# A change to a kernel

A Trainium2 kernel in Tile. Each change is traced through the code before it is run; then its result is given, and at the end why.

## The inputs

From the reference program:

~~~python
D_MODEL = 1024
BATCH = 1
SEQ = 512
DEPTH = 1
CHUNK = 64
N_HEADS_A = 4
HEAD_DIM_A = 64
WIDTH_A = N_HEADS_A * 2 * HEAD_DIM_A
Q_BLOCK = 128
N_HEADS_B = 8
HEAD_DIM_B = 64
WIDTH_B = N_HEADS_B * HEAD_DIM_B
N_PREV_CHUNKS = 8
REL_CLIP = 128
IN_COLS = 3 * WIDTH_A + 3 * WIDTH_B + 2 * D_MODEL
N_EXPERTS = 32
TOP_K = 4
D_FF = 1024
SWIGLU_ALPHA = 1.702
SWIGLU_LIMIT = 7.0
EXPERT_BLOCK = 128
DEEPNORM_ALPHA = (2 * DEPTH) ** 0.25
DEEPNORM_BETA = (8 * DEPTH) ** -0.25
LN_EPS = 1e-5
HEAD_DIM = D_MODEL // 16
NSA_HEADS = 6
NSA_KV_GROUPS = 2
NSA_HPG = NSA_HEADS // NSA_KV_GROUPS
CMP_BLOCK = 32
CMP_STRIDE = 16
CMP_HIDDEN = 2 * HEAD_DIM
SLC_BLOCK = 64
SLC_TOPN = 16
WINDOW = 512
NSA_QBLOCK = 64
FORCE_BONUS = 1000.0
NEG_BIG = -1e30
LB_FLOOR = 1e-30
SB_HEADS = 4
SB_QBLOCK = 128
HG_HEADS = 6
HG_KDIM = HEAD_DIM
HG_VDIM = HEAD_DIM
HG_CHUNK = 64
NUM_BUCKETS = 32
MAX_DISTANCE = 128
D_NSA = NSA_HEADS * HEAD_DIM
D_KV = NSA_KV_GROUPS * HEAD_DIM
D_SB = SB_HEADS * HEAD_DIM
def setup_inputs(seed=0):
    out = dict(first_inputs(seed))
    for name, value in second_inputs(seed + 1).items():
        if name != "x":
            out[name + "_2"] = value
    return out
def setup_inputs(seed=0):
    import zlib
    import numpy as np
    out = dict(_drawn_inputs(seed))
    spreads = {}
    factors = {'b_gate': 8.0,
     'lambda_q1': 24.477,
     'lambda_k1': 3.869,
     'lambda_q2': 4.906,
     'lambda_k2': 6.718,
     'subln_w': 5.452,
     'rel_bias': 8.0,
     'w_branch_b': 3.459,
     'b_router': 8.0,
     'b_exp_in': 8.0,
     'b_exp_out': 8.0,
     'cmp_pos_2': 8.0,
     'w_ck1_2': 5.547,
     'w_ck2_2': 5.529,
     'hg_norm_w_2': 5.943,
     'rel_bias_2': 5.089,
     'ln_b_2': 2.667}
    for name, (base, spread) in spreads.items():
        noise = np.random.default_rng([zlib.crc32(name.encode()), seed]).standard_normal(out[name].shape)
        drawn = base * np.exp(spread * noise) if base else spread * noise
        out[name] = jnp.asarray(drawn.astype(out[name].dtype))
    for name, factor in factors.items():
        out[name] = (out[name] * factor).astype(out[name].dtype)
    return out
~~~

## The kernel

This version passes the check below. Parts that the changes do not touch are left out, as marked.

~~~python
from contextlib import ExitStack, contextmanager
import numpy as np
import concourse.bacc as bacc
import concourse.bass as bass
import concourse.mybir as mybir
import concourse.tile as tile
from concourse._compat import with_exitstack
from concourse.bass_utils import run_bass_kernel_spmd
F32 = mybir.dt.float32
FR = mybir.dt.float32r
BF = mybir.dt.bfloat16
I32 = mybir.dt.int32
U32 = mybir.dt.uint32
AF = mybir.ActivationFunctionType
OP = mybir.AluOpType
AX = mybir.AxisListType
NEG = -1.0e30
ALPHA = 2.0 ** 0.25
NS, NH = 17, 10
LL = 4, 3
CE = 24
LP = 1
SM = 4
XO = "g0123"
MA, ME, MP, MV = 8, 14, 24, 34
HO, HI = 6, 3
W2 = 25
L2 = 1, 1
WC = 3
PV = (0,)
YS = ()
QT = "S"
MB = 0
SE = 12
PG = ()
FI = -1
RP = 1
HP = 50
F1, F2, F3 = "svpbqc", "h", "z"
WS, WN, WZ = 34, 78, 50
ZO = 3, 0, 1, 4, 2
FL, FS, FB = 9, 2, 0
AE = 29
RQ, LQ, S2 = 0, 0, 1
PO = (0, 1, 8, 12)
HK = (4, 5)
GE = 2
NL = "aAzZxyvw"
CH = "zZ"
P2 = 0
PB = 0
LE = 1
PS = (3,)
HF = 160
GX = 10
OL, OS, OL2, OS2, OE = 1, 1, 6, 0, 20
PK = [(k, i) for k in range(3) for i in range(4) if k < 2 or i]
GMAX = 7.0 * (1.0 + float(np.tanh(7.0 * 0.851)))
def f(ap):
    return ap.bitcast(F32)
def mix_in(main, fill, nm, nf):
    i = j = 0
    for _ in main:
        i += 1
        while j * nm < i * nf:
            j += 1
            if next(fill, 1):
                break
    for _ in fill:
        pass
def weave(*gs):
    gs = [[0.0, 1.0 / n, g] for g, n in gs]
    while gs:
        x = min(gs, key=lambda x: x[0])
        x[0] += x[1]
        if next(x[2], 1):
            gs.remove(x)
        else:
            yield
class K:
    def __init__(self, tc, ctx, a, out, dbg):
        self.tc, self.nc, self.a, self.out, self.dbg = tc, tc.nc, a, out, dbg
        E = ctx.enter_context
        self.const = E(tc.tile_pool(name="const", bufs=1))
        self.S = E(tc.tile_pool(name="S", bufs=NS))
        self.W = E(tc.tile_pool(name="W", bufs=2))
        self.P = E(tc.tile_pool(name="P", bufs=2, space=bass.MemoryType.PSUM))
        self.D = E(tc.tile_pool(name="D", bufs=1, space=bass.MemoryType.DRAM))
        self.n = self.nsc = 0
        self.ws_init()
    def uid(self, s):
        self.n += 1
        return f"{s}_{self.n}"
    def slot(self, shape, dt=FR, name="s", tag=None):
        small = tag == "H" if tag else int(np.prod(shape[1:])) <= 1024
        return self.S.tile(shape, dt, name=self.uid(name), tag="H" if small else "S", bufs=NH if small else NS)
    def ps(self, shape, tag, bufs):
        return self.P.tile(shape, F32, name=self.uid(tag), tag=tag, bufs=bufs)
    def mm(self, shape=(128, 512)):
        return self.ps(list(shape), "mm", 4)
    def tp(self, shape=(128, 4, 128)):
        return self.ps(list(shape), "tp", 2)
    def sc(self, shape=(128, 512)):
        return self.ps(list(shape), "sc", 2)
    def scm(self):
        self.nsc += 1
        return self.mm() if SM and self.nsc % SM == 0 else self.sc()
    def w(self, shape, dt, tag, bufs=2):
        return self.W.tile(shape, dt, name=self.uid(tag), tag=tag, bufs=bufs)
    def mm3(self, out, l, r, start, stop, **kw):
        (lh, ll), (rh, rl) = l, r
        mm = self.nc.tensor.matmul
        mm(out, lh, rh, start=start, stop=False, **kw)
        mm(out, lh, rl, start=False, stop=False, **kw)
        return mm(out, ll, rh, start=False, stop=stop, **kw)
    def mm3s(self, ops, start, stop):
        for x, y in ((0, 0), (0, 1), (1, 0)):
            for out, l, r in ops:
                self.nc.tensor.matmul(out, l[x], r[y], start=start and x == y, stop=stop and x == 1)
    def split(self, src, hi, lo, scale=1.0, eng=None):
        nc = self.nc
        h = nc.scalar.activation(hi, src, AF.Copy, scale=scale)
        if scale == 1.0:
            l = (eng or nc.vector).tensor_tensor(lo, src, f(hi), op=OP.subtract)
        else:
            l = nc.vector.scalar_tensor_tensor(lo, src, scale, f(hi), op0=OP.mult, op1=OP.subtract)
        return h, l
    @contextmanager
    def behind(self, *ins):
        here = self.nc.cur_bb.bb.instructions
        with ExitStack() as st:
            for i in ins:
                if i is not None and any(x is i.ins for x in here):
                    st.enter_context(self.tc.issue_after(i.ins))
            yield
    def ws_init(self):
        self.plan, self.raws, self.ready = [], [], []
        self.ws_ld = self.ws_sp = self.ws_used = 0
        self.last_hi = self.last_lo = None
        self.look_l, self.look_s = 2, 1
        self.ws_cap = self.moe_at = 1 << 30
    def ws_add(self, shape, *pieces, joint=False, extra=False):
        self.plan.append((shape, pieces, joint, extra))
    def ws_cols(self, w, c0, n):
        w3 = w.rearrange("(k p) c -> p k c", p=128)[:, :, c0:c0 + n]
        self.ws_add([128, w3.shape[1], n], (lambda r: r, w3))
    def ws_wide(self, w, c0):
        w3 = w.rearrange("(k p) c -> p k c", p=128)
        for x in range(2):
            self.ws_add([128, 4, 512], (lambda r: r, w3[:, 4 * x:4 * x + 4, c0:c0 + 512]))
    def mm_wide(self, ps, l, w, c=0, n=512):
        for k in range(8):
            self.mm3(ps, l(k), (w[k // 4][0][:, k % 4, c:c + n], w[k // 4][1][:, k % 4, c:c + n]), k == 0, k == 7)
# ... lines 154 to 176 left out
    def ws_get(self):
        i = self.ws_used
        self.ws_used += 1
        self.ws_pump(i + 1 + self.look_s + self.look_l, i + 1 + self.look_s)
        r = self.ready[i]
        self.ready[i] = None
        return r
    def gb(self, g, b):
        t = self.slot([128, 2, 1024], F32, "gb")
        for i, n in enumerate((g, b)):
            ap = self.a[n]
            self.nc.sync.dma_start(t[:, i, :], bass.AP(tensor=ap.tensor, offset=ap.offset, ap=[[0, 128], [1, 1024]]))
        return t[:, 0, :], t[:, 1, :]
    def consts(self):
        nc, c = self.nc, self.const
        t = self.w([128, 512], I32, "s")
        nc.gpsimd.iota(t[:, :128], pattern=[[1, 128]], base=0, channel_multiplier=-1)
        self.ident = c.tile([128, 128], F32, name="ident")
        nc.vector.tensor_scalar(self.ident, t[:, :128], 0.0, None, op0=OP.is_equal)
        self.ones = c.tile([128, 128], F32, name="ones")
        nc.vector.memset(self.ones, 1.0)
        self.eps = c.tile([128, 1], F32, name="eps")
        nc.vector.memset(self.eps, 1e-5)
        self.mhalf = c.tile([128, 8], F32, name="mhalf")
        nc.vector.memset(self.mhalf, -0.5)
    def dists(self):
        nc = self.nc
        self.dist = self.slot([128, 512], F32, "dist")
        t2 = self.w([128, 512], I32, "s")
        nc.gpsimd.iota(t2, pattern=[[1, 512]], base=-384, channel_multiplier=-1)
        nc.scalar.activation(self.dist, t2, AF.Abs)
# ... lines 208 to 226 left out
        for i, sl in enumerate(sls):
# ... lines 228 to 230 left out
    def transp(self, src, i, hi, lo):
        nc = self.nc
        for g in range(2):
            tp = self.tp()
            for k in range(4):
                nc.tensor.transpose(tp[:, k, :], src[:, (4 * g + k) * 128:(4 * g + k + 1) * 128], self.ident)
            self.split(tp, hi[g][:, :, i * 128:(i + 1) * 128], lo[g][:, :, i * 128:(i + 1) * 128])
    def block1(self):
# ... lines 239 to 242 left out
        xT = [xs[i // 2][:, i % 2, :] for i in range(4)]
# ... lines 244 to 251 left out
        def gate_cols(n):
            jj, t, x = n // 4, n // 2 % 2, n % 2
            self.ws_cols(w_in, 3072 + t * 1024 + jj * 256 + 128 * x, 128)
# ... lines 255 to 281 left out
        hd = self.D.tile([512, 1024], F32, name="hd")
# ... lines 283 to 290 left out
        def proj_t(ps, w, c):
            for k in range(8):
                self.mm3(ps, (w[0][:, k, c:c + 128], w[1][:, k, c:c + 128]), rt(k), k == 0, k == 7)
                yield
# ... lines 295 to 328 left out
        def scores(qk, i, biases):
            kl = (i + 1) * 128
            sc = [self.sc() for _ in range(2)]
            q = slice(i * 128, i * 128 + 128)
            ps = [slice(0, 64), slice(64, 128)]
            self.mm3s([(sc[s][:, :kl], (qk[p, 0, 0, q], qk[p, 0, 1, q]), (qk[p, 1, 0, :kl], qk[p, 1, 1, :kl]))
                       for s, p in enumerate(ps)], True, True)
            return [self.softmax_exp(sc[s], kl, biases[s][:, 512 - kl:]) for s in range(2)]
# ... lines 337 to 345 left out
            def finish(i, p0):
                self.pT(p0, i, aT[:, i, :])
                yield
                self.pv(o, i, lambda kt: vt[:, kt, vc], aT[:, i, :])
# ... lines 350 to 388 left out
            def finish(i, ps):
                for s, p0 in enumerate(ps):
                    self.pT(p0, i, aTs[s][:, i, :])
                yield
                self.pv2(o, i, lambda s, kt: vt[:, kt, vc[s]], lambda s: aTs[s][:, i, :])
                yield
                yield
# ... lines 396 to 411 left out
        def gate(n):
            jj, t, x = n // 4, n // 2 % 2, n % 2
            if n % 4 == 0:
                gts[jj] = self.slot([128, 2, 2, 512], F32, "gt")
            ps = self.mm()
            yield from proj_t(ps, self.ws_get(), 0)
            j = 8 * t + 2 * jj + x
            nc.scalar.activation(gts[jj][:, t, x, :], ps, AF.Tanh, scale=0.5, bias=hbg[:, j:j + 1])
        mTh = [self.slot([128, 4, 512], FR, "mTh") for _ in range(2)]
        mTl = [self.slot([128, 4, 512], FR, "mTl") for _ in range(2)]
        def branch(hf):
            for q in range(4):
# ... lines 424 to 428 left out
                for t in range(2):
                    ps = self.mm()
                    for k in range(4):
                        cs = slice(q % 2 * 128, q % 2 * 128 + 128)
                        self.mm3(ps, (wts[t][0][:, k, cs], wts[t][1][:, k, cs]),
                                 (outT[t][0][k], outT[t][1][k]), k == 0, k == 3)
# ... lines 435 to 440 left out
        def fill(u):
            if u < 7:
                yield from unit_proj(u + 1)
            for n in range(u, GX if u == 7 else u + 1):
                yield from gate(n)
        first = unit_proj(0)
        for i in range(4):
            h = self.slot([128, 1024], F32, "h4")
            with tc.high_priority(HP):
                self.ln(xT[i], g, b, h, "p", LP)
                self.transp(h, i, hTh, hTl)
            if i == FI:
# ... lines 453 to 460 left out
        lam4 = self.slot([128, 4, 64], F32, "lam4")
        for j, n in enumerate(("lambda_q1", "lambda_k1", "lambda_q2", "lambda_k2")):
            nc.scalar.dma_start(lam4[:, j, :], bass.AP(tensor=a[n].tensor, offset=a[n].offset, ap=[[0, 128], [1, 64]]))
        sub = c.tile([128, 1], F32, name="sub")
        nc.scalar.dma_start(sub, a["subln_w"].rearrange("(p o) -> p o", o=1))
        bgate = c.tile([128, 16], F32, name="bgate")
        nc.scalar.dma_start(bgate, a["b_gate"])
        lamj = self.w([128, 512], F32, "s")[:, :64]
        lams = c.tile([128, 4], F32, name="lams")
# ... lines 470 to 473 left out
        nlam = c.tile([128, 1], F32, name="nlam")
        nc.vector.scalar_tensor_tensor(nlam, lams[:, 1:2], -0.2, lams[:, 0:1], op0=OP.add, op1=OP.subtract)
        nc.vector.tensor_scalar(sub, sub, 0.8, None, op0=OP.mult)
        hbg = c.tile([128, 16], F32, name="hbg")
        nc.vector.tensor_scalar(hbg, bgate, 0.5, None, op0=OP.mult)
        for u in range(8):
            if u == 2:
                rbd = self.D.tile([128, 8, 384], F32, name="rbd")
                nrb0 = c.tile([128, 8], F32, name="nrb0")
                for hf in range(2):
                    rb = self.slot([128, 4, 384], F32, "rb")
                    nc.scalar.dma_start(rb[:, :, 127:384],
                                        bass.AP(tensor=a["rel_bias"].tensor, offset=a["rel_bias"].offset + hf * 4 * 257,
                                                ap=[[0, 128], [257, 4], [1, 257]]))
                    nc.vector.tensor_copy(rb[:, :, 0:127], rb[:, :, 127:128].to_broadcast([128, 4, 127]))
                    nc.vector.tensor_scalar(rb, rb, -1.0, None, op0=OP.mult)
                    nc.gpsimd.dma_start(rbd[:, 4 * hf:4 * hf + 4, :], rb)
# ... lines 491 to 518 left out
        h1d = self.D.tile([512, 1024], F32, name="h1d")
        self.h1d = h1d
        def sink(i, h1):
            if not S2:
                yield
            tk = slice(128 * i, 128 * i + 128)
            nc.scalar.dma_start(h1d[tk, :], h1)
            if self.dbg == "h1":
                nc.sync.dma_start(self.out[tk, :], h1)
            self.route_t(i, h1)
            if S2:
                yield
            self.route(i)
# ... lines 532 to 536 left out
        def w_in(e):
            for k in range(8):
                n = 1024 if e == 0 and k in HK else 2048
                for c in range(0, 2048, n):
                    self.ws_add([128, n], (lambda r: r, a["w_exp_in"][e, k * 128:(k + 1) * 128, c:c + n]),
                                extra=n == 1024)
        def w_out(e):
            for k in range(4):
                self.ws_add([128, 2, 1024], (lambda r: r, a["w_exp_out"][e, k * 256:(k + 1) * 256, :]
                                             .rearrange("(p k) c -> p k c", k=2)))
# ... lines 547 to 553 left out
    def moe_consts(self):
# ... lines 555 to 557 left out
        self.br = c.tile([128, 32], F32, name="br")
        ap = a["b_router"]
        nc.scalar.dma_start(self.br, bass.AP(tensor=ap.tensor, offset=ap.offset, ap=[[0, 128], [1, 32]]))
        it = self.w([128, 512], I32, "s")
        nc.gpsimd.iota(it[:, :128], pattern=[[1, 128]], base=1, channel_multiplier=0)
        self.iota1 = c.tile([128, 128], F32, name="iota1")
        nc.vector.tensor_copy(self.iota1, it[:, :128])
        self.iota32 = c.tile([128, 32], F32, name="iota32")
        nc.vector.tensor_scalar(self.iota32, self.iota1[:, :32], -1.0, None, op0=OP.add)
        it = self.w([128, 512], I32, "s")
        nc.gpsimd.iota(it[:, :128], pattern=[[1, 128]], base=0, channel_multiplier=-1)
        self.tri = c.tile([128, 128], BF, name="tri")
        nc.vector.tensor_scalar(self.tri, it[:, :128], 0.0, None, op0=OP.is_gt)
        self.onesb = c.tile([128, 128], BF, name="onesb")
        nc.vector.memset(self.onesb, 1.0)
        self.pidx = c.tile([128, 1], F32, name="pidx")
        nc.vector.tensor_scalar(self.pidx, it[:, 0:1], -1.0, None, op0=OP.mult)
        self.pbig = c.tile([128, 1], F32, name="pbig")
        nc.vector.tensor_scalar(self.pbig, self.pidx, 4096.0, None, op0=OP.add)
        self.pidx1 = c.tile([128, 1], F32, name="pidx1")
        nc.vector.tensor_scalar(self.pidx1, self.pidx, 1.0, None, op0=OP.add)
        e64 = c.tile([128, 32], FR, name="e64")
        nc.gpsimd.memset(f(e64), 0.0)
        for i in range(2):
            sl = slice(32 * i, 32 * i + 32)
            nc.vector.tensor_copy(e64[sl, :], self.ident[sl, sl])
        self.e64 = e64
        self.selb = c.tile([128, 4, 32], BF, name="selb")
        self.posm = c.tile([128, 4, 32], F32, name="posm")
        self.V = c.tile([128, 4, 32, 6], BF, name="V")
        for i in range(4):
            nc.vector.memset(self.V[:, i, :, 1], 128.0 * i - 4096.0)
        self.m6 = c.tile([128, 6], F32, name="m6")
        nc.vector.memset(self.m6, 1.0)
        nc.vector.memset(self.m6[:, 3:4], 0.0)
        self.gate_in, self.hx = {}, {}
        self.G = c.tile([128, 4, 32], F32, name="G")
        self.ybuf = self.D.tile([2048, 1024], F32, name="ybuf")
        self.identb = c.tile([128, 128], BF, name="identb")
        nc.vector.tensor_copy(self.identb, self.ident)
    def oh4(self, ixf):
        oh = self.w([128, 4, 32], F32, "oh4", 1)
        self.nc.vector.tensor_tensor(oh, self.iota32[:, None, :].to_broadcast([128, 4, 32]),
                                     ixf[:, :, None].to_broadcast([128, 4, 32]), op=OP.is_equal)
        return oh
    def route_t(self, i, h1):
        nc = self.nc
        hx = self.hx[i] = self.slot([128, 8, 128], F32, "hx")
        for g in range(2):
            tp = self.tp()
            for k in range(4):
                nc.tensor.transpose(tp[:, k, :], h1[:, (4 * g + k) * 128:(4 * g + k + 1) * 128], self.ident)
            nc.scalar.copy(hx[:, 4 * g:4 * g + 4, :], tp)
    def route(self, i):
        nc, hx = self.nc, self.hx.pop(i)
        ps = self.sc()
# ... lines 614 to 624 left out
        sel = self.w([128, 32], F32, "sel")
        nc.vector.tensor_reduce(out=sel, in_=oh.rearrange("p j e -> p e j"), axis=AX.X, op=OP.add)
        nc.vector.tensor_copy(self.selb[:, i, :], sel)
        pp = self.sc()
# ... lines 629 to 631 left out
        cs = self.w([128, 32], F32, "cs")
        nc.vector.tensor_tensor_scan(cs, sel, self.iota32[:, 0:1].to_broadcast([128, 32]), 0.0, op0=OP.add, op1=OP.add)
        nc.vector.tensor_scalar(self.V[:, i, :, 2], cs, -1.0, 512.0, op0=OP.add, op1=OP.mult)
        nc.vector.tensor_scalar(self.V[:, i, :, 0], self.posm[:, i, :], -1.0, self.pidx1, op0=OP.mult, op1=OP.add)
        self.gate_in[i] = mx, ixf
    def gates_of(self, i):
        nc = self.nc
        mx, ixf = self.gate_in.pop(i)
        nm = self.w([128, 1], F32, "nm")
        nc.vector.tensor_scalar(nm, mx[:, 0:1], -1.0, None, op0=OP.mult)
        g4 = self.w([128, 4], F32, "g4")
        sm = self.w([128, 1], F32, "gsm")
        nc.scalar.activation(g4, mx[:, 0:4], AF.Exp, bias=nm, accum_out=sm)
        nc.vector.reciprocal(sm, sm)
        nc.vector.tensor_scalar(g4, g4, sm, None, op0=OP.mult)
        oh = self.oh4(ixf)
        nc.vector.tensor_tensor(oh, oh, g4[:, :, None].to_broadcast([128, 4, 32]), op=OP.mult)
        nc.vector.tensor_reduce(out=self.G[:, i, :], in_=oh.rearrange("p j e -> p e j"), axis=AX.X, op=OP.add)
        self.split3(self.G[:, i, :], self.V[:, i, :, 3:6])
    def split3(self, src, dst):
        nc = self.nc
        r = self.w([128, 32], F32, "sp3")[:, :src.shape[1]]
        nc.vector.tensor_copy(dst[:, :, 0], src)
        nc.vector.tensor_tensor(r, src, dst[:, :, 0], op=OP.subtract)
        nc.vector.tensor_copy(dst[:, :, 1], r)
        nc.vector.tensor_tensor(dst[:, :, 2], r, dst[:, :, 1], op=OP.subtract)
    def moe_bias(self):
        nc, a = self.nc, self.a
        self.bin = self.slot([128, 2048], FR, "bin")
        nc.gpsimd.memset(f(self.bin[64:128, :]), 0.0)
        for c in range(2):
            sl = slice(1024 * c, 1024 * c + 1024)
            raw = self.slot([64, 1024], F32, "braw")
            for i in range(2):
                nc.gpsimd.dma_start(raw[32 * i:32 * i + 32, :], a["b_exp_in"][:, sl])
            nc.scalar.activation(self.bin[:64, sl], raw, AF.Copy)
            nc.vector.tensor_tensor(raw[32:64, :], raw[32:64, :], f(self.bin[32:64, sl]), op=OP.subtract)
            nc.scalar.activation(self.bin[32:64, sl], raw[32:64, :], AF.Copy)
    def moe_xg(self):
        xg = self.slot([128, 2, 1024], F32, "xg")
        self.xg = [xg[:, i, :] for i in range(2)]
        for x in self.xg:
            self.nc.gpsimd.memset(x, 0.0)
    def plane_zero(self):
        nc = self.nc
        z = self.slot([128, 1024], F32, "z0")
        nc.gpsimd.memset(z, 0.0)
        for i in range(4):
            nc.scalar.dma_start(self.ybuf[1536 + 128 * i:1664 + 128 * i, :], z)
    def acc_load(self):
        nc = self.nc
        self.acc = [self.slot([128, 2, 1024], F32, "acc") for _ in range(2)]
        bout = self.slot([32, 1024], F32, "bout")
        nc.gpsimd.dma_start(bout, self.a["b_exp_out"])
        for i in range(4):
            nc.gpsimd.dma_start(self.acc[i // 2][:, i % 2, :], self.h1d[128 * i:128 * i + 128, :])
        return bout
    def acc_bias(self, bout):
        nc = self.nc
        for i in range(4):
# ... lines 692 to 695 left out
            for n in range(2):
                pb = self.sc()
                nsl = slice(512 * n, 512 * n + 512)
                nc.tensor.matmul(pb, gT, bout[:, nsl], start=True, stop=True)
                av = self.acc[i // 2][:, i % 2, nsl]
                nc.vector.scalar_tensor_tensor(av, av, ALPHA, pb, op0=OP.mult, op1=OP.add)
    def onehot(self, e):
        oh = self.w([128, 4, 128], BF, "oh", 1)
        self.nc.vector.tensor_tensor(oh, self.iota1[:, None, :].to_broadcast([128, 4, 128]),
                                     self.posm[:, :, e:e + 1].to_broadcast([128, 4, 128]), op=OP.is_equal)
        return oh
    def moe_index(self, e, gates=True):
        oh, V = self.onehot(e), [self.V[:, i, e, :] for i in range(4)]
        if not gates:
            return self.slots_of(oh, V), None
        nc = self.nc
        ps = self.tp()
# ... lines 713 to 719 left out
    def slots_of(self, oh, V):
        nc = self.nc
        ps = self.tp()
        for i in range(4):
            nc.tensor.matmul(ps[:, 0, :3], oh[:, i, :], V[i][:, 0:3], start=i == 0, stop=i == 3)
        ixf = self.w([128, 2], F32, "sxf")
        nc.vector.tensor_reduce(out=ixf[:, 1:2], in_=ps[:, 0, 0:3], axis=AX.X, op=OP.add)
        nc.vector.tensor_reduce(out=ixf[:, 0:1], in_=ps[:, 0, 0:2], axis=AX.X, op=OP.add)
        ix = self.w([128, 2], I32, "sx", 6)
        nc.vector.tensor_scalar(ix, ixf, self.pbig, None, op0=OP.add)
        return ix.bitcast(U32)
    def gates_at(self, oh, V):
        nc = self.nc
        ps = self.tp()
        for i in range(4):
            nc.tensor.matmul(ps[:, 0, :3], oh[:, i, :], V[i][:, 3:6], start=i == 0, stop=i == 3)
        g = self.w([128, 1], F32, "sg", 4)
        nc.vector.tensor_reduce(out=g, in_=ps[:, 0, 0:3], axis=AX.X, op=OP.add)
        return g
    def moe_gather(self, e, ix):
        nc = self.nc
        xg = self.xg[e % 2]
        nc.gpsimd.indirect_dma_start(out=xg, out_offset=None, in_=self.h1d[:, :],
                                     in_offset=bass.IndirectOffsetOnAxis(ap=ix[:, 0:1], axis=0),
                                     bounds_check=511, oob_is_err=False)
        return xg
    def t128(self, src, scale=1.0):
        xT = [self.slot([128, 8, 128], FR, "xT") for _ in range(2)]
        for _ in self.t128_in(xT, src, scale):
            pass
        return xT
    def t128_in(self, xT, src, scale=1.0, pairs=False):
        nc = self.nc
        for g in range(2):
            tp = self.tp()
            for k in range(4):
                c0 = k // 2 * 256 + k % 2
                nc.tensor.transpose(tp[:, k, :], src[g][:, c0:c0 + 255:2] if pairs else src[g][:, k * 128:(k + 1) * 128],
                                    self.ident)
            ks = slice(4 * g, 4 * g + 4)
            self.split(tp, xT[0][:, ks, :], xT[1][:, ks, :], scale)
            yield
    def moe_h(self, xT, ones, brow, get, hb=None, beside=None):
        nc = self.nc
        hb = hb or [self.mm() for _ in range(4)]
        for n in range(4):
            nc.tensor.matmul(hb[n], ones, brow[:, n * 512:(n + 1) * 512], start=True, stop=False)
        k = n = 0
        while k < 8:
            wh, wl = get()
            for c in range(0, wh.shape[1], 512):
                at = self.mm3(hb[n], (xT[0][:, k, :], xT[1][:, k, :]), (wh[:, c:c + 512], wl[:, c:c + 512]), False, k == 7)
                k, n = k + n // 3, (n + 1) % 4
                if beside and n == 0 and k < 8:
                    with self.tc.issue_after(at.ins):
                        next(beside, 0)
        for _ in beside or ():
            pass
        return hb
    def swiglu(self, hb):
        nc = self.nc
        r = []
        for n in range(2):
            t = self.w([128, 512], F32, "s", 2)
            u = self.w([128, 512], F32, "p", 4)
            with self.behind(self.last_hi):
                nc.scalar.activation(t, hb[n], AF.Tanh, scale=0.851)
                nc.scalar.activation(u, hb[2 + n], AF.Identity, bias=1.0)
            nc.vector.scalar_tensor_tensor(t, t, 1.0, hb[n], op0=OP.add, op1=OP.mult)
            nc.vector.tensor_scalar(u, u, 8.0, -6.0, op0=OP.min, op1=OP.max)
            nc.vector.scalar_tensor_tensor(u, t, GMAX, u, op0=OP.min, op1=OP.mult)
            r.append(u)
        return r
    def moe_y(self, aT, get, bank=None):
        yb = [(bank or self.sc)() for _ in range(2)]
        k = n = 0
        while k < 8:
            wh, wl = get()
            if len(wh.shape) == 3:
                wh, wl = (x.rearrange("p k c -> p (k c)") for x in (wh, wl))
            for c in range(0, wh.shape[1], 512):
                self.mm3(yb[n], (aT[0][:, k, :], aT[1][:, k, :]), (wh[:, c:c + 512], wl[:, c:c + 512]), k == 0, k == 7)
                k, n = k + n, 1 - n
        return yb
    def y_out(self, yb, ix, g):
        nc = self.nc
        y = self.slot([128, 1024], F32, "h4")
        with self.behind(self.last_hi):
            for n in range(2):
                nc.scalar.activation(y[:, n * 512:n * 512 + 512], yb[n], AF.Copy, scale=g)
        self.moe_scatter(y, ix)
    def moe_scatter(self, y, ix):
        self.nc.gpsimd.indirect_dma_start(out=self.ybuf[:, :], out_offset=bass.IndirectOffsetOnAxis(ap=ix[:, 1:2], axis=0),
                                          in_=y, in_offset=None, bounds_check=2047, oob_is_err=False)
    def plane(self, k):
        r = []
        for i in range(4):
            n = 2 if k in PS else 1
            if i % n == 0:
                yp = self.slot([128, n, 1024], F32, "yp")
                r0 = k * 512 + i * 128
                (self.nc.sync if k in YS else self.nc.gpsimd).dma_start(yp, self.ybuf[r0:r0 + 128 * n, :].rearrange("(i p) c -> p i c", p=128))
            r.append(yp[:, i % n, :])
        return k, r
    def combine(self, k, yp, tiles=range(4)):
        for i in tiles:
            av = self.acc[i // 2][:, i % 2, :]
            (self.nc.gpsimd if (k, i) in PK else self.nc.vector).tensor_tensor(av, av, yp[i], op=OP.add)
    def count(self):
# ... lines 829 to 832 left out
        self.xb = xb = c.tile([128, 32], F32, name="xb")
# ... lines 834 to 836 left out
        self.nx = c.tile([128, 2], F32, name="nx")
        nc.vector.tensor_reduce(out=self.nx[:, 0:1], in_=xb, axis=AX.X, op=OP.add)
        nxi = c.tile([128, 2], I32, name="nxi")
        nc.vector.tensor_copy(nxi[:, 0:1], self.nx[:, 0:1])
        self.nxi = nxi
    def overflow(self, free):
        nc, a = self.nc, self.a
        n = nc.values_load(self.nxi[0:1, 0:1], min_val=0, max_val=16)
        with self.tc.If(n > 0):
            with self.tc.For_i(0, n, 1) as j:
                t = self.slot([128, 256], F32, "ovf")
                jf, ef, bf, ecol = (t[:, x:x + 1] for x in range(4))
                cum, le, oe = t[:, 32:64], t[:, 64:96], t[:, 96:128]
                nc.vector.tensor_copy(jf, self.iota32[:, bass.ds(j, 1)])
                nc.vector.tensor_tensor_scan(cum, self.xb, self.iota32[:, 0:1].to_broadcast([128, 32]), 0.0, op0=OP.add, op1=OP.add)
                nc.vector.tensor_scalar(le, cum, jf, None, op0=OP.is_le)
                nc.vector.tensor_reduce(out=ef, in_=le, axis=AX.X, op=OP.add)
                nc.vector.tensor_tensor(le, le, self.xb, op=OP.mult)
                nc.vector.tensor_reduce(out=bf, in_=le, axis=AX.X, op=OP.add)
                nc.vector.tensor_tensor(bf, jf, bf, op=OP.subtract)
                nc.vector.tensor_scalar(bf, bf, 1.0, 128.0, op0=OP.add, op1=OP.mult)
                ei = self.w([128, 1], I32, "ovi", 1)
                nc.vector.tensor_copy(ei, ef)
                er = nc.sync.value_load(ei[0:1, 0:1], min_val=0, max_val=31)
                nc.vector.tensor_scalar(oe, self.iota32, ef, None, op0=OP.is_equal)
                pr = t[:, 128:256].rearrange("p (i e) -> p i e", i=4)
                pos = t[:, 4:8]
                oeb = oe[:, None, :].to_broadcast([128, 4, 32])
                nc.vector.tensor_tensor(pr, self.posm, oeb, op=OP.mult)
                nc.vector.tensor_reduce(out=pos, in_=pr, axis=AX.X, op=OP.add)
                nc.vector.tensor_scalar(pos, pos, bf, None, op0=OP.subtract)
                oh = self.w([128, 4, 128], BF, "oh", 1)
                nc.vector.tensor_tensor(oh, self.iota1[:, None, :].to_broadcast([128, 4, 128]),
                                        pos[:, :, None].to_broadcast([128, 4, 128]), op=OP.is_equal)
                V = self.w([128, 4, 6], BF, "ovV", 1)
                nc.vector.tensor_copy(V, self.V[:, :, 0, :])
                nc.vector.tensor_scalar(V[:, :, 0], pos, -1.0, self.pidx1, op0=OP.mult, op1=OP.add)
                nc.vector.tensor_tensor(pr, self.V[:, :, :, 2], oeb, op=OP.mult)
                nc.vector.tensor_reduce(out=t[:, 8:12], in_=pr, axis=AX.X, op=OP.add)
                nc.vector.tensor_copy(V[:, :, 2], t[:, 8:12])
                nc.vector.tensor_tensor(pr, self.G, oeb, op=OP.mult)
                nc.vector.tensor_reduce(out=t[:, 12:16], in_=pr, axis=AX.X, op=OP.add)
                self.split3(t[:, 12:16], V[:, :, 3:6])
                ix = self.slots_of(oh, [V[:, i, :] for i in range(4)])
                g = self.gates_at(oh, [V[:, i, :] for i in range(4)])
                x = self.moe_gather(free, ix)
                xT = self.t128([x[:, :512], x[:, 512:]])
                nc.vector.tensor_scalar(ecol, self.pidx, 32.0, -32.0, op0=OP.is_ge, op1=OP.mult)
                nc.vector.tensor_tensor(ecol, ecol, self.pidx, op=OP.add)
                e64 = self.w([64, 2], FR, "ove", 1)
                nc.vector.tensor_scalar(e64[:, 0:1], ecol[:64, :], ef[:64, :], None, op0=OP.is_equal)
                w1 = a["w_exp_in"][bass.ds(er, 1)].rearrange("o (k p) c -> p (o k) c", p=128)
                w2 = a["w_exp_out"][bass.ds(er, 1)].rearrange("o (k p) c -> p (o k) c", p=128)
                it = iter([w[:, k, c:c + 512] for w in (w1, w2) for k in range(8) for c in range(0, w.shape[2], 512)])
                def get():
                    raw, hi, lo = self.w([128, 512], F32, "bias", 3), self.w([128, 512], FR, "p", 4), self.w([128, 512], FR, "p", 4)
                    nc.sync.dma_start(raw, next(it))
                    self.split(raw, hi, lo)
                    return hi, lo
                hb = self.moe_h(xT, e64[:, 0:1].to_broadcast([64, 128]), self.bin[:64, :], get)
                aT = self.t128(self.swiglu(hb), 0.5)
                self.y_out(self.moe_y(aT, get), ix, g)
    def moe(self):
        nc = self.nc
        self.look_l, self.look_s = LL
        self.ws_cap = self.moe_end
        if MB == 1:
            self.moe_bias()
        self.ws_pump(self.ws_used + FL, self.ws_used + FS)
        if MB == 2:
            self.moe_bias()
        self.moe_xg()
        ix, xg, xT, gs = {}, {}, {}, {}
        for e in range(2):
            with self.tc.high_priority(RQ if e == 0 else 0):
                ix[e], _ = self.moe_index(e, False)
                xg[e] = self.moe_gather(e, ix[e])
            if FB == e:
                self.tc.no_sync_barrier()
        x0 = xg.pop(0)
        xT[0] = self.t128([x0[:, :512], x0[:, 512:]])
        aT = r = None
        def y(e):
            self.y_out(self.moe_y(aT, self.ws_get, self.mm if e == 0 else None), ix.pop(e), gs.pop(e))
        def gates():
            for i in range(4):
                self.gates_of(i)
            for x in range(3):
                gs[x] = self.gates_at(self.onehot(x), [self.V[:, i, x, :] for i in range(4)])
        def beside(e):
            nonlocal aT
            if e == 0:
                yield
            elif r is not None:
                aT = [self.slot([128, 8, 128], FR, "xT") for _ in range(2)]
                yield from self.t128_in(aT, r, 0.5, True)
            if e < 31:
                x = xg.pop(e + 1)
                xT[e + 1] = [self.slot([128, 8, 128], FR, "xT") for _ in range(2)]
                yield from self.t128_in(xT[e + 1], [x[:, :512], x[:, 512:]])
        for e in range(32):
            if e == OE:
# ... lines 939 to 954 left out
            if e == 31:
# ... lines 956 to 958 left out
                for i in range(4):
                    nc.tensor.matmul(tp[:, i, :], oh[:, i, :], self.identb, start=True, stop=True)
                ohT = self.slot([128, 512], FR, "ohT")
                nc.scalar.copy(ohT, tp.rearrange("p i t -> p (i t)"))
                pl = [self.plane(1)]
                y(30)
                late = [self.plane(k) for k in (2, 3)[:P2]]
            hb = self.moe_h(xT.pop(e), self.e64[:, e:e + 1].to_broadcast([128, 128]), self.bin, self.ws_get,
                            [x() for x in (self.sc, self.mm) * 2] if e == 1 else None, beside(e))
            if e == AE + 1:
# ... lines 969 to 971 left out
            if e == 0 and GE == 1:
                gates()
            r = self.swiglu(hb)
            if e == 0 and GE == 2:
                gates()
            if 0 < e < 31:
                y(e - 1)
            if e in (OE - 1, 30, 31):
                aT = [self.slot([128, 8, 128], FR, "xT") for _ in range(2)]
                for _ in self.t128_in(aT, r, 0.5, True):
                    pass
                r = None
# ... lines 984 to 994 left out
        if not PB & 1:
            self.combine(*pl[0])
        yt = self.slot([128, 2, 1024], FR, "yt")
        for n in range(2):
            nsl = slice(512 * n, 512 * n + 512)
            self.split(yb[n], yt[:, 0, nsl], yt[:, 1, nsl])
        def last(i):
            if i > 1 or not PB & 2 << i:
                self.combine(*pl[1], (i,))
            for n in range(2):
                nsl = slice(512 * n, 512 * n + 512)
                ps = self.mm()
                for x in range(2):
                    nc.tensor.matmul(ps, ohT[:, 128 * i:128 * i + 128], yt[:, x, nsl], start=x == 0, stop=x == 1)
                av = self.acc[i // 2][:, i % 2, nsl]
                nc.vector.scalar_tensor_tensor(av, ps, self.G[:, i, 31:32], av, op0=OP.mult, op1=OP.add)
        self.moe_last = last
    def softmax_exp(self, sc, kl, bias):
        nc = self.nc
        s = self.w([128, 512], F32, "s", 2)
        mn = self.w([128, 1], F32, "mn", 4)
        nc.vector.tensor_tensor_reduce(s[:, :kl], sc[:, :kl], bias, op0=OP.add, op1=OP.min, scale=1.0, scalar=3e38,
                                       accum_out=mn)
        p = self.w([128, 512], F32, "p", 4)
        sm = self.w([128, 1], F32, "sm", 6)
        nc.scalar.activation(p[:, :kl], s[:, :kl], AF.Exp, scale=-1.0, bias=mn, accum_out=sm)
        return p, sm
    def pT(self, p, i, aT):
        tp = self.tp()
        for kt in range(i + 1):
            self.nc.tensor.transpose(tp[:, kt, :], p[:, kt * 128:(kt + 1) * 128], self.ident)
        kl = 128 * i + 128
        self.nc.scalar.copy(aT[:, :kl], tp.rearrange("p k t -> p (k t)")[:, :kl])
    def pv(self, o, i, v, aT, start=True, stop=True):
        for kt in range(i + 1):
            self.nc.tensor.matmul(o[:, i * 128:(i + 1) * 128], v(kt), aT[:, kt * 128:(kt + 1) * 128],
                                  start=start and kt == 0, stop=stop and kt == i)
    def pv2(self, o, i, v, aT, start=True, stop=True):
        for kt in range(i + 1):
            for s in range(2):
                self.nc.tensor.matmul(o[64 * s:64 * s + 64, i * 128:(i + 1) * 128], v(s, kt), aT(s)[:, kt * 128:(kt + 1) * 128],
                                      start=start and kt == 0, stop=stop and kt == i)
    def block2_plan(self):
        w, a = self.a["w_in_2"], self.a
        c0 = 0
        for n in [512] + [128] * 10 + [256, 128, 18] + [128] * 7 + ["w_ck1_2", "w_cv1_2"] + [128] * 8:
            if isinstance(n, str):
                for x in range(2):
                    self.ws_add([128, 8, 128], (lambda r: r, a[n][1024 * x:1024 * x + 1024].rearrange("(k p) c -> p k c", p=128)),
                                joint=True)
            else:
                if n == 512:
# ... lines 1047 to 1052 left out
    def block2_load(self):
        nc, c, a = self.nc, self.const, self.a
        cs = self.slot([128, 512], F32, "cst")
        nc.gpsimd.dma_start(cs, a["cst"][:, 0:512])
        lb = c.tile([128, 6, 3], F32, name="lb")
        nc.gpsimd.dma_start(lb[:, 0, :], a["hg_lb_2"])
        self.hnw = c.tile([128, 3], F32, name="hnw")
        nc.gpsimd.dma_start(self.hnw, a["hg_norm_w_2"])
        return cs, lb
    def block2_consts(self, cs, lb):
        nc, c, a = self.nc, self.const, self.a
        self.tmask = c.tile([128, 6, 64], mybir.dt.uint8, name="tmask")
        nc.vector.tensor_copy(self.tmask.rearrange("p a b -> p (a b)"), cs[:, :384])
        self.triI = c.tile([128, 128], F32, name="triI")
        nc.vector.tensor_copy(self.triI, cs[:, 384:512])
        tt, ts = nc.vector.tensor_tensor, nc.vector.tensor_scalar
        tt(lb[:, 1, :], lb[:, 0, :], lb[:, 0, :], op=OP.subtract)
        nc.scalar.activation(lb[:, 1, :], lb[:, 1, :], AF.Exp)
        nc.vector.reciprocal(lb[:, 2, :], lb[:, 1, :])
        tt(lb[:, 1, :], lb[:, 1, :], lb[:, 2, :], op=OP.mult)
        tt(lb[:, 1, :], lb[:, 1, :], lb[:, 1, :], op=OP.subtract)
        ts(lb[:, 2, :], lb[:, 1, :], 1e-30, None, op0=OP.max)
        ts(lb[:, 4, :], lb[:, 1, :], -1.0, 1.0, op0=OP.mult, op1=OP.add)
        nc.scalar.activation(lb[:, 5, :], lb[:, 4, :], AF.Ln)
        self.lb = lb
    def block2_bias(self):
# ... lines 1079 to 1084 left out
        self.t5d = self.D.tile([128, 6, 384], F32, name="t5d")
        self.t5f = c.tile([128, 6], F32, name="t5f")
# ... lines 1087 to 1104 left out
    def block2(self):
        nc, a = self.nc, self.a
        TT, TS, STT, ACT = nc.vector.tensor_tensor, nc.vector.tensor_scalar, nc.vector.scalar_tensor_tensor, nc.scalar.activation
# ... lines 1108 to 1113 left out
        x2d = self.D.tile([512, 1024], F32, name="x2d")
# ... lines 1115 to 1119 left out
        T = {}
        def hv_proj(i, w):
            ps = self.mm()
            self.mm_wide(ps, lambda k: rtt(k, i), w)
            nc.scalar.copy(T["hv"][:, i, :], ps)
# ... lines 1125 to 1140 left out
        def proj_t(n=128):
            w = self.ws_get()
            ps = self.mm()
            for k in range(8):
                self.mm3(ps[:n], (w[0][:, k, :], w[1][:, k, :]), rt(k), k == 0, k == 7)
                yield
            self.pj = ps
        def P_fq(j):
            T["hj", j] = self.slot([128, 4, 512], F32, "hj")
            yield from proj_t()
            nc.vector.tensor_copy(T["hj", j][:, 0, :], self.pj)
            yield from proj_t()
            nc.scalar.copy(T["hj", j][:, 1, :], self.pj)
# ... lines 1154 to 1193 left out
        def P_blocks():
# ... lines 1195 to 1197 left out
            for t in range(2):
                yield from proj_t()
                Yr = self.slot([128, 16, 2, 32], F32, "Yr")
                Y = self.slot([128, 16, 2, 64], FR, "Y")
# ... lines 1202 to 1259 left out
        def P_nq():
            nq = self.slot([128, 2, 2, 512], FR, "nq")
            T["nq"] = [nq[:, 0], nq[:, 1], self.slot([128, 2, 512], FR, "nq")]
            for j in range(3):
                yield from proj_t()
                self.split(self.pj, T["nq"][j][:, 0, :], T["nq"][j][:, 1, :], scale=-0.125)
        def silu(dst):
            t = self.w([128, 512], F32, "s", 2)
            ACT(t, self.pj, AF.Tanh, scale=0.5)
            STT(dst, t, 1.0, self.pj, op0=OP.add, op1=OP.mult)
        mT = {}
        def mslot(j):
            q = j // 4
            if q not in mT:
                mT[q] = self.slot([128, 4, 512], FR, "mTh"), self.slot([128, 4, 512], FR, "mTl")
            return mT[q][0][:, j % 4, :], mT[q][1][:, j % 4, :]
        def P_zh():
            for j in range(3):
                yield from proj_t()
                z = self.slot([128, 512], F32, "z")
                silu(z)
                tp = self.tp()
                for c in range(4):
                    nc.tensor.transpose(tp[:, c, :], T["ho"][:, j, 128 * c:128 * c + 128], self.ident)
                t = self.w([128, 512], F32, "p", 4)
                STT(t, tp.rearrange("p c t -> p (c t)"), self.hnw[:, j:j + 1], z, op0=OP.mult, op1=OP.mult)
                self.split(t, *mslot(5 + j), scale=0.5)
        def P_z():
            z4, z1 = self.slot([128, 4, 512], F32, "z4"), self.slot([128, 512], F32, "z1")
            z = [z4[:, x, :] for x in range(4)] + [z1]
            for x, j in enumerate(ZO):
                yield from proj_t()
                silu(z[x])
                T["z", j] = z[x]
        def mix(j, o):
            while ("z", j) not in T:
                yield
            t = self.w([128, 512], F32, "p", 4)
            TT(t, T["z", j], o, op=OP.mult)
            self.split(t, *mslot(j), scale=0.5)
        lb = self.lb
        hps = slice(0, 64), slice(64, 128)
        def hgrn_in(j):
# ... lines 1303 to 1312 left out
            B = f_
# ... lines 1314 to 1337 left out
        def hgrn_tree(j):
            S4, B, q, key, att = T["hg", j]
            for lv in range(6):
                half = 2 << lv
                L = S4[:, 2 + lv % 2, :]
# ... lines 1343 to 1345 left out
                R = Bv[:, :, 0, half - 1:half].to_broadcast([128, 4 * nb, half])
# ... lines 1347 to 1350 left out
                Q = T["Q"][:, lv % 2]
# ... lines 1352 to 1364 left out
        def hgrn_out(j):
            S4, B, q, key, att = T.pop(("hg", j))
            QK = self.slot([128, 2, 512], F32, "hw")
# ... lines 1368 to 1374 left out
            D = self.w([128, 4], F32, "hD")
# ... lines 1376 to 1383 left out
            S = self.w([128, 128], F32, "hS", 2)
# ... lines 1385 to 1387 left out
            for c in range(4):
                cs = slice(128 * c, 128 * c + 128)
                if c < 3:
                    U = self.sc()
# ... lines 1392 to 1414 left out
        def hgrn():
            T["ho"] = self.slot([128, 3, 512], F32, "ho")
            T["Q"] = self.slot([128, 2, 2, 256], F32, "hq", QT)
            nc.gpsimd.memset(T["Q"], 0.0)
            for j in range(5):
                yield from weave(*[(g(x), n) for g, x, n in ((hgrn_out, j - 2, HO), (hgrn_tree, j - 1, 12), (hgrn_in, j, HI))
                                   if 0 <= x < 3])
        def stick():
            c0 = (0, 0, 384, 640)
            def pair():
                return self.slot([128, 2, 512], F32, "sa"), self.slot([128, 2, 768], F32, "sb")
            def at(p, kt, x=slice(None)):
                return p[kt > 0][:, x, c0[kt]:c0[kt] + 512 - 128 * kt]
            for j in range(2):
# ... lines 1429 to 1519 left out
                def finish(i, br, ps):
                    aT = self.slot([128, 2, 512], F32, "aT")
                    for s, p0 in enumerate(ps):
                        self.pT(p0, i, aT[:, s, :])
                    yield
                    self.pv2(o, i, lambda s, kt: T["v"][:, br, kt, 64 * s:64 * s + 64], lambda s: aT[:, s, :],
                             False, br == 1 and i == 3)
                    yield
                    yield
# ... lines 1529 to 1552 left out
        def chain(*gs):
            for x in gs:
                yield from x
        for _ in P_fq(0):
            pass
        def bias():
            self.block2_bias()
            yield
        def some(g, n):
            for _ in range(n):
                if next(g, 1):
                    break
                yield
# ... lines 1566 to 1579 left out
        def sink(i, y):
            q = 512 if i == 3 else 1024
            for c in range(0, 1024, q):
                (nc.scalar if c else nc.sync).dma_start(self.out[128 * i:128 * i + 128, c:c + q], y[:, c:c + q])
            yield
# ... lines 1585 to 1620 left out
def tile_kernel(ctx: ExitStack, tc: tile.TileContext, a, out, dbg=None):
    k = K(tc, ctx, a, out, dbg)
    k.block1()
    if dbg not in ("attn", "merged", "h1"):
        k.moe()
        k.block2()
# ... lines 1627 to 1638 left out
    def pair(c0):
        return [c0 + 64 * h + d for h in (0, 3, 1, 4, 2, 5) for d in range(64)]
    def span(c0, n):
        return list(range(c0, c0 + n))
# ... lines 1643 to 1671 left out
def build(arrs, out_shape=(512, 1024), dbg=None):
    nc = bacc.Bacc("TRN2", target_bir_lowering=False, num_devices=1)
    aps = {}
    for n, v in arrs.items():
        aps[n] = nc.dram_tensor(f"in_{n}_dram", v.shape, mybir.dt.from_np(v.dtype), kind="ExternalInput").ap()
    o = nc.dram_tensor("out_0_dram", out_shape, F32, kind="ExternalOutput").ap()
    with tile.TileContext(nc) as tc:
        tile_kernel(tc, aps, o, dbg)
    return nc
def kernel(**inputs):
    arrs = lay_out(inputs)
    nc = build(arrs)
    r = run_bass_kernel_spmd(nc, [{f"in_{n}_dram": v for n, v in arrs.items()}], core_ids=[0])
    return r.results[0]["out_0_dram"].reshape(1, 512, 1024)
~~~

## The check

Each version is built for the chip and then run in the instruction-level simulator with its race detector on. The run must end, and the outputs must be finite and agree with the reference within bounds. A version can fail by a data race, a semaphore race, a deadlock, NaN or inf, wrong values, a read of memory that it has not written, or a refusal by the build. The simulator fills memory that was never written with NaN and refuses most reads of bytes that still belong to an earlier tile. Tile gives a tile its slot at its first write; tiles of one tag take their slots in the order in which the code first writes them, while other ready work may be reordered; a deadlock over slots is found when the kernel is built.

## Change 1, to the kernel above

~~~diff
--- before.py
+++ after.py
@@ -577,8 +577,7 @@
         self.pidx1 = c.tile([128, 1], F32, name="pidx1")
         nc.vector.tensor_scalar(self.pidx1, self.pidx, 1.0, None, op0=OP.add)
         e64 = c.tile([128, 32], FR, name="e64")
-        nc.gpsimd.memset(f(e64), 0.0)
-        for i in range(2):
+        for i in range(4):
             sl = slice(32 * i, 32 * i + 32)
             nc.vector.tensor_copy(e64[sl, :], self.ident[sl, sl])
         self.e64 = e64
@@ -657,16 +656,15 @@
         nc.vector.tensor_tensor(dst[:, :, 2], r, dst[:, :, 1], op=OP.subtract)
     def moe_bias(self):
         nc, a = self.nc, self.a
-        self.bin = self.slot([128, 2048], FR, "bin")
-        nc.gpsimd.memset(f(self.bin[64:128, :]), 0.0)
-        for c in range(2):
-            sl = slice(1024 * c, 1024 * c + 1024)
-            raw = self.slot([64, 1024], F32, "braw")
-            for i in range(2):
-                nc.gpsimd.dma_start(raw[32 * i:32 * i + 32, :], a["b_exp_in"][:, sl])
-            nc.scalar.activation(self.bin[:64, sl], raw, AF.Copy)
-            nc.vector.tensor_tensor(raw[32:64, :], raw[32:64, :], f(self.bin[32:64, sl]), op=OP.subtract)
-            nc.scalar.activation(self.bin[32:64, sl], raw[32:64, :], AF.Copy)
+        self.bin = self.slot([128, 1024], FR, "bin", "S")
+        raw = self.slot([128, 1024], F32, "braw")
+        for i in range(4):
+            nc.gpsimd.dma_start(raw[32 * i:32 * i + 32, :], a["b_exp_in"][:, i // 2 * 1024:i // 2 * 1024 + 1024])
+        nc.scalar.activation(self.bin, raw, AF.Copy)
+        for i in (1, 3):
+            ps = slice(32 * i, 32 * i + 32)
+            nc.vector.tensor_tensor(raw[ps, :], raw[ps, :], f(self.bin[ps, :]), op=OP.subtract)
+            nc.scalar.activation(self.bin[ps, :], raw[ps, :], AF.Copy)
     def moe_xg(self):
         xg = self.slot([128, 2, 1024], F32, "xg")
         self.xg = [xg[:, i, :] for i in range(2)]
@@ -762,8 +760,9 @@
     def moe_h(self, xT, ones, brow, get, hb=None, beside=None):
         nc = self.nc
         hb = hb or [self.mm() for _ in range(4)]
-        for n in range(4):
-            nc.tensor.matmul(hb[n], ones, brow[:, n * 512:(n + 1) * 512], start=True, stop=False)
+        for n in range(2):
+            for x, hp in enumerate((slice(0, 64), slice(64, 128))):
+                nc.tensor.matmul(hb[n + 2 * x], ones[hp, :], brow[hp, n * 512:(n + 1) * 512], start=True, stop=False)
         k = n = 0
         while k < 8:
             wh, wl = get()
@@ -881,10 +880,10 @@
                 g = self.gates_at(oh, [V[:, i, :] for i in range(4)])
                 x = self.moe_gather(free, ix)
                 xT = self.t128([x[:, :512], x[:, 512:]])
-                nc.vector.tensor_scalar(ecol, self.pidx, 32.0, -32.0, op0=OP.is_ge, op1=OP.mult)
-                nc.vector.tensor_tensor(ecol, ecol, self.pidx, op=OP.add)
-                e64 = self.w([64, 2], FR, "ove", 1)
-                nc.vector.tensor_scalar(e64[:, 0:1], ecol[:64, :], ef[:64, :], None, op0=OP.is_equal)
+                nc.vector.tensor_tensor(oe, oe, f(self.e64), op=OP.mult)
+                nc.vector.tensor_reduce(out=ecol, in_=oe, axis=AX.X, op=OP.add)
+                e64 = self.w([128, 2], FR, "ove", 1)
+                nc.vector.tensor_copy(e64[:, 0:1], ecol)
                 w1 = a["w_exp_in"][bass.ds(er, 1)].rearrange("o (k p) c -> p (o k) c", p=128)
                 w2 = a["w_exp_out"][bass.ds(er, 1)].rearrange("o (k p) c -> p (o k) c", p=128)
                 it = iter([w[:, k, c:c + 512] for w in (w1, w2) for k in range(8) for c in range(0, w.shape[2], 512)])
@@ -893,7 +892,7 @@
                     nc.sync.dma_start(raw, next(it))
                     self.split(raw, hi, lo)
                     return hi, lo
-                hb = self.moe_h(xT, e64[:, 0:1].to_broadcast([64, 128]), self.bin[:64, :], get)
+                hb = self.moe_h(xT, e64[:, 0:1].to_broadcast([128, 128]), self.bin, get)
                 aT = self.t128(self.swiglu(hb), 0.5)
                 self.y_out(self.moe_y(aT, get), ix, g)
     def moe(self):
~~~

### Trace

1. The diff, hunk by hunk.
- moe_consts: the GpSimd memset of `e64` goes. The copies from `self.ident[sl, sl]` run for i = 0..3 instead of 0..1.
- moe_bias: `self.bin` shrinks from [128, 2048] to [128, 1024], with tag "S" forced. Two [64, 1024] `braw` tiles become one [128, 1024]. Four DMAs fill 32 rows each, one ACT Copy covers all rows, and the low-part correction runs for i = 1 and 3.
- moe_h: four bias matmuls become K=64 halves on partitions 0:64 and 64:128, into `hb[n + 2 * x]`.
- overflow, selector: `ecol` is rebuilt from `oe * e64`, and the `ove` tile goes from [64, 2] to [128, 2].
- overflow, call: the operands are now 128 partitions high.

2. `e64` without its memset. Are all bytes written? The slices are 0:32, 32:64, 64:96 and 96:128, each with 32 columns from `self.ident[sl, sl]`. The tile is [128, 32], so the four copies cover it exactly. The diagonal block of the identity is a 32x32 identity, so e64[p, c] = 1 when p mod 32 = c. Input and output of each copy start on the same partition (0, 32, 64 or 96), and each has one SBUF input, so the two-input quadrant hazard in the Trainium skill's VectorE page does not arise. `self.ident` is written in `consts`; the `tri` code and this loop both come after it in moe_consts' use. No NaN source is left here.

3. The DMAs into `raw`. `i // 2 * 1024` gives 0, 0, 1024, 1024. Rows 0:32 and 32:64 receive columns 0..1023 of `b_exp_in`; rows 64:96 and 96:128 receive columns 1024..2047. The old code read the same ranges through `sl` for c = 0 and 1, so the input has 2048 columns and nothing is out of bounds. The four writes are disjoint, and the ACT Copy reads all of them, so Tile's dependencies make it wait for four completions.

4. The hi/lo split. Copy writes hi = round(raw) on 128 rows. For i=1, rows 32:64: raw becomes raw - hi, and bin is then overwritten with the rounded remainder. For i=3, rows 96:128 do the same. Could the subtract read bin after it is overwritten? The second Copy reads `raw[ps, :]`, which the subtract writes, so it follows the subtract. The subtract has two SBUF inputs, `raw[ps, :]` and `f(self.bin[ps, :])`, both starting at partition 32 or both at 96: same quadrant. The result is hiA, loA, hiB, loB in four row blocks, where A is columns 0..1023 and B the rest.

5. Slots. [128, 1024] FR would have gone to tag "H" by size; `tag == "H"` is false for "S", so `small` is False and the tile stays in the S family, whose slots already hold 2048-element tiles. Its S count is unchanged. H demand drops from two `braw` tiles to one, of 4 KiB per partition, no larger than the other H tiles. The lifetime of `raw` ends at the last Copy. No extra holder of an H slot appears, so no slot cycle is added. Nothing reads past column 1023 of bin: the largest slice is n=1, 512:1024.

6. moe_h by hand.
- n=0, x=0: hb[0], rows 0:64, bin columns 0:512, that is b[0:512].
- n=0, x=1: hb[2], rows 64:128, columns 0:512, that is b[1024:1536].
- n=1, x=0: hb[1], b[512:1024].
- n=1, x=1: hb[3], columns 512:1024 of the B half, that is b[1536:2048].

These equal the old `n * 512` ranges for hb[0..3]. The sum over 64 rows selects row e (hi) and row 32+e (lo), or 64+e and 96+e, each once. The value is hi + lo as before.

7. Are the operands legal at partition 64? `ones[hp, :]` slices dim 0 of a [128, 128] view with step 0 in the free dim; dim 0 keeps its one-row step. Both operands start at 64, so the row tile agrees with both, as the Trainium skill's TensorE page demands for tile positions. `scores` issues K=64 matmuls on `slice(64, 128)` with FR operands too. The output has 128 partitions, so `start=True` covers all four quadrants of the bank.

8. Row tiles sharing a bank? The PSUM page of the Trainium skill says two TensorE writes from different row tiles into one bank collide. The 0:64 tile writes hb[0] and hb[1]; the 64:128 tile writes hb[2] and hb[3]. Each hb is its own PSUM tile, and two live tiles never share a bank. Later full K=128 matmuls occupy both row halves, so they are not a disjoint row tile running beside the bias one; matmuls also start and complete in program order. For e=1 the list is sc, mm, sc, mm, again four distinct banks.

9. First-write order is now hb[0], hb[2], hb[1], hb[3]. Can a mm slot stall? For e of 2 and more, four mm tiles need the four slots. Earlier holders are the previous hb tiles, freed by `swiglu`, which reads hb[0], hb[2], hb[1], hb[3]; or, after e=1, two of its hb tiles and the two of `y(0)`, freed by `y_out`. All those readers stand before the new matmuls and none needs the new tiles. For e=1 the sc pair is written hb[0], hb[2] and the mm pair hb[1], hb[3], unchanged within each tag. No cycle forms.

10. Overflow. `oe` holds (c == e). After `oe * f(self.e64)` it holds 1 only at c = e with p mod 32 = e; the reduce gives ecol[p] = 1 for p = e, 32+e, 64+e, 96+e. Is the old `oe` still wanted? `oeb` is read by the products with posm, V and G, all earlier in the text, and the overwrite is tracked as WAR. `self.e64` differs from the local `e64`, so no unbound name. ecol is `t[:, 3:4]` and oe is `t[:, 96:128]`: no overlap. The copy writes column 0 of the FR tile, and only column 0 is broadcast. Per-partition size stays 8 bytes. The moe_h call takes 128 rows on both sides, as the new slices need.

11. Other readers. Lines of moe, acc_bias and route are partly left out; the printed uses of `e64` and `bin` are all converted.

12. Weighing. No fault was found. The riskiest new access is the K=64 bias matmul at partitions 64:128 into `hb[n + 2 * x]`; it is closed by that index, which gives each row half its own banks, and by `brow[hp, n*512:(n+1)*512]`, which yields the right columns. The forecast is that the version passes.

Verdict before the run: it passes the check (chance of passing: 91 in 100).

### Result

The version passed the check. It also gave the right result on a Trainium2 chip.

## Why change 1 passed

A near version deadlocked:

~~~text
DeadlockException: Deadlock detected!
Tile h4_762_3477 (needed by I-3486, InstTensorScalarPtr from kernel.py::222) is waiting for a slot of tag 'H' of pool 'S' (bufs=10); all of that tag's slots are held by bin_735_3294, hr_737_3306, hr_738_3307, hr_739_3308, hr_740_3309, raw_755_3439, raw_756_3441, raw_757_3443, raw_758_3445, wr_731_3247.
Tile bmv_789_3616 (needed by I-3617, InstBNStatsAggregate from kernel.py::215) is waiting for a slot of tag 'bmv' of pool 'W' (bufs=2); all of that tag's slots are held by bmv_764_3481, bmv_772_3534.
If the tiles on a line above must be live at the same time, raise bufs= for their tag or give some of them another tag.
[cut]
~~~

From that version to this one:

~~~diff
--- before.py
+++ after.py
@@ -657,5 +657,5 @@
     def moe_bias(self):
         nc, a = self.nc, self.a
-        self.bin = self.slot([128, 1024], FR, "bin")
+        self.bin = self.slot([128, 1024], FR, "bin", "S")
         raw = self.slot([128, 1024], F32, "braw")
         for i in range(4):
~~~

The easiest place to break was the slot family of the shrunken bias tile. `slot` sets `small = tag == "H" if tag else int(np.prod(shape[1:])) <= 1024`. At [128, 2048] `bin` went to "S"; at [128, 1024] the size rule alone sends it to "H". `moe_h` reads `brow` for every expert, so the slot stays occupied across the MoE.

The near version lacked only the `"S"` argument. Its message lists the ten holders of tag 'H' (bufs=10): `bin_735_3294`, four `hr`, four `raw` and `wr_731_3247`, while `h4_762_3477` waits. The holder `bin_735_3294` is the one the differing line moves. The second line, on `bmv`, is likely a consequence. With `"S"` forced, `bin` keeps the S slot the old tile had, and H also loses one of its two `braw` tiles.

The arithmetic holds too. The four copies make `e64[p, c]` 1 where p mod 32 = c. The rows of `bin` are high and low parts of columns 0..1023, then of 1024..2047. `hb[n + 2 * x]` sends each 64-row half to its own PSUM tiles, with `brow[hp, n * 512:(n + 1) * 512]` as the matching columns.

The trace in hindsight. Step 5 decided it: `small` is False for the forced "S", so no long-lived H holder is added. It did not name the 10-slot limit or how long `bin` lives, which the near run shows to matter. Step 7's remark that `scores` has FR operands is a guess, since the making of `qk` is left out; step 11 names left-out lines. The result settles the doubts about K=64 matmuls at partition 64 and about first-write order in steps 7 to 9. Whether the overflow loop of step 10 ran on these inputs is not shown.

To carry over. When a long-lived tile is shrunk in a kernel that picks its pool tag by size, check which tag the new shape selects and whether that tag's slots suffice with one held throughout.
